# A change to a kernel

A Trainium2 kernel in raw Bass. Each change is traced through the code before it is run; then its result is given, and at the end why.

## The inputs

From the reference program:

~~~python
D_MODEL = 2048
BATCH = 1
SEQ = 256
DEPTH = 2
DIFF_HEADS = 8
DIFF_QK_DIM = 64
DIFF_V_DIM = 128
DIFF_WIDTH = DIFF_HEADS * DIFF_V_DIM
MLA_HEADS = 8
MLA_Q_RANK = 512
MLA_KV_RANK = 512
MLA_NOPE_DIM = 128
MLA_ROPE_DIM = 64
MLA_V_DIM = 128
MLA_WIDTH = MLA_HEADS * MLA_V_DIM
MIX_WIDTH = DIFF_WIDTH + MLA_WIDTH
IN_SIZES = (
    DIFF_HEADS * 2 * DIFF_QK_DIM,
    DIFF_HEADS * 2 * DIFF_QK_DIM,
    DIFF_WIDTH,
    DIFF_WIDTH,
    MLA_Q_RANK,
    MLA_KV_RANK,
    MLA_ROPE_DIM,
    MLA_WIDTH,
)
IN_WIDTH = sum(IN_SIZES)
ROPE_THETA = 10000.0
NUM_BUCKETS = 32
MAX_DISTANCE = 128
BLOCK_Q = 128
EPS = 1e-6
NEG_INF = -1e30
DEPTH_2 = 1
SSM_HEAD_DIM = 64
SSM_HEADS = D_MODEL // SSM_HEAD_DIM
D_SSM = SSM_HEADS * SSM_HEAD_DIM
SSM_GROUPS = 8
HEADS_PER_GROUP = SSM_HEADS // SSM_GROUPS
D_STATE = 128
CONV_WIDTH = 4
SSD_CHUNK = 128
D_XBC = D_SSM + 2 * SSM_GROUPS * D_STATE
ATT_HEAD_DIM = 128
ATT_HEADS = D_MODEL // ATT_HEAD_DIM
D_ATT = ATT_HEADS * ATT_HEAD_DIM
def setup_inputs(seed=0):
    out = dict(first_inputs(seed))
    for name, value in second_inputs(seed + 1).items():
        if name != "x":
            out[name + "_2"] = value
    return out
def setup_inputs(seed=0):
    import zlib
    import numpy as np
    out = dict(_drawn_inputs(seed))
    spreads = {}
    factors = {'diff_subln_g': 5.012, 'mla_q_norm_g': 8.0, 'mla_kv_norm_g': 8.0, 'conv_b_2': 5.491}
    for name, (base, spread) in spreads.items():
        noise = np.random.default_rng([zlib.crc32(name.encode()), seed]).standard_normal(out[name].shape)
        drawn = base * np.exp(spread * noise) if base else spread * noise
        out[name] = __import__('jax').numpy.asarray(drawn.astype(out[name].dtype))
    for name, factor in factors.items():
        out[name] = (out[name] * factor).astype(out[name].dtype)
    return out
~~~

## The kernel

This version passes the check below. Parts that the changes do not touch are left out, as marked.

~~~python
import math
from contextlib import ExitStack, contextmanager
import concourse.bass as bass
from concourse import mybir
F32 = mybir.dt.float32
F32R = mybir.dt.float32r
ALU = mybir.AluOpType
ACT = mybir.ActivationFunctionType
ET = mybir.EngineType
AX = mybir.AxisListType
P = 128
D = 2048
S = 256
T = S // P
DEPTH = 2
UNIT = 512
KC = 2
CHUNK = KC * UNIT
RING = 4
KT = D // P
UC = KT // KC
# ... lines 22 to 24 left out
DH, DQK, DV = 8, 64, 128
MH, NOPE, ROPE, MV = 8, 128, 64, 128
QR = KVR = 512
W_IN = 6208
SH, SG, HPG, SN = 32, 8, 4, 128
HD = 64
# ... lines 31 to 40 left out
B_PRE, B_MLP, B_SSM, B_CW, B_CB, B_DTB, B_AL, B_DS = 0, 16, 32, 48, 176, 208, 240, 272
B_N = 304
class Mark:
    def __init__(self, sem, n, frames):
        self.sem, self.n, self.frames = sem, n, frames
class Marks:
    def __init__(self, nc, plan):
        self.nc, self.plan, self.stack = nc, plan, []
        self.count, self.named = {}, {}
        self.eng = {"pe": nc.tensor, "act": nc.scalar, "dve": nc.vector, "pool": nc.gpsimd,
                    "sp": nc.sync}
        self.handle = {}
    def add(self, name, handle, start=0):
        self.handle[name], self.count[name] = handle, start
    def stride(self, frame, sem):
        return self.plan.get((frame, sem), 0)
    @contextmanager
    def loop(self, name, n, carry=()):
        for eng, names in carry:
            for m in names:
                if m in self.named:
                    self.wait(eng, self.named[m])
        start = dict(self.count)
        with self.nc.Fori(0, n, engines=(ET.PE, ET.Activation, ET.DVE, ET.Pool)) as i:
            frame = {"name": name, "var": i, "n": n, "live": True, "marks": {}}
            self.stack.append(frame)
            yield i
            self.stack.pop()
            frame["live"] = False
        for s in self.count:
            self.plan[(name, s)] = self.count[s] - start[s]
            self.count[s] = start[s] + n * (self.count[s] - start[s])
        for k, m in frame["marks"].items():
            self.plan[(name, "last", k)] = (m.sem, m.n)
    def done(self, ins, sem, name=None, by=1):
        ins.then_inc(self.handle[sem], by)
        self.count[sem] += by
        return self.keep(name, Mark(sem, self.count[sem], list(self.stack)))
    def keep(self, name, m):
        if name:
            self.named[name] = m
            for f in self.stack:
                f["marks"][name] = m
        return m
    def value(self, sem, n, frames, back=None):
        v = n
        for f in frames:
            st = self.stride(f["name"], sem)
            if f["live"]:
                k = f["var"]
                v = v + (k * st if st else 0)
                if f is back:
                    assert not self.plan.get("real") or n - st > 0, (sem, n, st)
# ... lines 94 to 97 left out
    def wait_value(self, eng, sem, v, alone=True):
        self.eng[eng].wait_ge(self.handle[sem], v)
        if alone and not isinstance(v, int):
            self.eng[eng].sem_inc(self.handle["holder_" + eng])
    def wait(self, eng, m):
        if m is not None:
            self.wait_value(eng, m.sem, self.value(m.sem, m.n, m.frames))
    def wait_last(self, eng, name):
# ... lines 106 to 110 left out
        last = self.plan.get((f["name"], "last", name))
        if last is None:
            return self.wait(eng, self.named.get(name))
        sem, n = last
        self.wait_value(eng, sem, self.value(sem, n, list(self.stack), back=f))
def build(nc, plan, x, layer_c, w_in, w_uq, w_ukv, w_out, rel_table, block_c, rows_c, w_in_2,
          w_out_2, w_up, w_down, c_ident, c_tri, c_mask, c_bucket, c_rope, out):
    with ExitStack() as ctx:
        def sb(name, shape, dt=F32):
            return ctx.enter_context(nc.sbuf_tensor(name, shape, dt))
        def sem(name):
            return ctx.enter_context(nc.semaphore(name))
        M = Marks(nc, plan)
        pe, act, dve, pool, sp = nc.tensor, nc.scalar, nc.vector, nc.gpsimd, nc.sync
        wait, done, last, keep = M.wait, M.done, M.wait_last, M.keep
        raw = sb("raw", [P, RING, CHUNK])
        w_hi = sb("w_hi", [P, RING, CHUNK], F32R)
        w_lo = sb("w_lo", [P, RING, CHUNK], F32R)
        a_hi = sb("a_hi", [P, KT, S], F32R)
        a_lo = sb("a_lo", [P, KT, S], F32R)
        b_hi = sb("b_hi", [P, 2 * GT, S], F32R)
        b_lo = sb("b_lo", [P, 2 * GT, S], F32R)
        xres = sb("xres", [P, T, D])
        ident = sb("ident", [P, P])
# ... lines 135 to 139 left out
        bc = sb("bc", [P, B_N])
        ARENA = 21 * 1024
        arena = sb("arena", [P, ARENA])
        stat = sb("stat", [P, 128])
        def cut(at, *shape):
            n = 1
            for v in shape:
                n *= v
            assert at + n <= ARENA, (at, n)
            ap = arena[:, at:at + n]
            if len(shape) == 2:
                return ap.rearrange("p (a b) -> p a b", b=shape[1])
            if len(shape) == 3:
                return ap.rearrange("p (a b c) -> p a b c", b=shape[1], c=shape[2])
            return ap
        pg = ctx.enter_context(nc.psum_tensor("pg", [P, 2, 2, 512], F32))
        pa = ctx.enter_context(nc.psum_tensor("pa", [P, 4, 512], F32))
        bias_dram = nc.dram_tensor("bias_scratch", (P, DH, 512), F32, kind="Internal").ap()
        for e in ("pe", "act", "dve", "pool"):
            M.add(e, sem(f"progress_{e}"), CREDIT)
            M.eng[e].sem_inc(M.handle[e], CREDIT)
        for e in ("pe", "act", "dve", "pool", "sp"):
            M.handle["holder_" + e] = sem(f"holder_{e}")
        landed = [sem(f"landed{s}") for s in range(RING)]
        M.add("rounded", sem("rounded"))
        M.add("split", sem("split"), RING)
        dve.sem_inc(M.handle["split"], RING)
        M.add("used", sem("used"))
        M.count["unit"] = 0
        M.add("out_a", sem("out_a"), 2)
        M.add("out_v", sem("out_v"), 2)
        act.sem_inc(M.handle["out_a"], 2)
# ... lines 172 to 177 stand in the diff
        def stream():
            c = [0]
            def load(src, n, k, base):
                s = c[0] % RING
                num = base + c[0]
                M.wait_value("sp", "split", num + 1)
                dst = raw[:, s, 0:k * n].rearrange("p (k n) -> p k n", k=k)
                sp.dma_start(dst, src.rearrange("(k p) n -> p k n", p=P)).then_inc(landed[s], 32)
# ... lines 186 to 194 left out
            with sp.Fori(0, DEPTH) as l:
# ... lines 196 to 205 left out
                def low_rank(w, c0, cn, h0, hn):
                    for j in range(2):
                        s = c[0] % RING
                        M.wait_value("sp", "split", lb + c[0] + 1)
                        for k in range(KC):
                            dst = raw[:, s, k * UNIT:(k + 1) * UNIT].rearrange("p (h c) -> p h c", h=hn)
                            r0 = (j * KC + k) * P
                            sp.dma_start(dst, w[r0:r0 + P, h0:h0 + hn, c0:c0 + cn]).then_inc(
# ... lines 214 to 255 left out
            for j in range(RING):
                s = (c[0] + j) % RING
                M.wait_value("sp", "split", c[0] + j + 1)
                sp.dma_start(raw[:, s, :].rearrange("p (k n) -> p k n", k=KC),
                             w_down[0:KC * P, 0:UNIT].rearrange("(k p) n -> p k n", p=P)).then_inc(
# ... lines 261 to 264 left out
        def split_next():
            s = M.count["rounded"] % RING
            M.count[f"landed{s}"] += 32
            M.wait_value("act", f"landed{s}", here(f"landed{s}"), alone=False)
            if chunk_no[0]:
                M.wait_value("act", "used", here("used"), alone=False)
            done(act.copy(w_hi[:, s, :], raw[:, s, :]), "rounded")
            M.wait_value("dve", "rounded", here("rounded"), alone=False)
# ... lines 273 to 275 left out
        def host(steps):
            hosted["at"], hosted["steps"] = 0, steps
            for f in steps.get(-1, ()):
                f()
        def multiply(emit):
            s = M.count["used"] % RING
            M.wait_value("pe", "split", here("used") + RING + 1, alone=False)
# ... lines 283 to 288 left out
        def column_chunk(s, k0, par, first, final, a0):
            ins = None
            for kk in range(KC):
                for f in range(4):
                    wh = w_hi[:, s, kk * UNIT + f * P:kk * UNIT + (f + 1) * P]
                    wl = w_lo[:, s, kk * UNIT + f * P:kk * UNIT + (f + 1) * P]
                    o = pg[:, par, f // 2, (f % 2) * S:(f % 2 + 1) * S]
                    ah, al = a_hi[:, a0 + k0 + kk, :], a_lo[:, a0 + k0 + kk, :]
                    for n, (l, r) in enumerate(((wh, ah), (wh, al), (wl, ah))):
                        ins = pe.matmul(o, l, r, start=(first and kk == 0 and f % 2 == 0 and n == 0),
# ... lines 299 to 304 stand in the diff
                wh, wl = w_hi[:, s, kk * n:(kk + 1) * n], w_lo[:, s, kk * n:(kk + 1) * n]
                for t in range(T):
                    ah = (act_hi or a_hi)[:, a0 + k0 + kk, t * P:(t + 1) * P]
                    al = (act_lo or a_lo)[:, a0 + k0 + kk, t * P:(t + 1) * P]
                    for m, (l, r) in enumerate(((ah, wh), (ah, wl), (al, wh))):
                        ins = pe.matmul(pg[:, par, t, 0:n], l, r,
                                        start=(first and kk == 0 and m == 0),
                                        stop=(final and kk == kc - 1 and m == 2))
            return ins
        def unit(kind, evac, chunks=UC, a0=0, n=UNIT, kc=KC, hi=None, lo=None, after=None):
            par = M.count["unit"] % 2
            M.wait_value("pe", "out_a", here("unit") + 1)
            M.wait_value("pe", "out_v", here("unit") + 1)
            for j in range(chunks):
# ... lines 319 to 324 stand in the diff
                multiply(emit)
            M.count["unit"] += 1
            complete = Mark("used", M.count["used"], list(M.stack))
            wait("act", complete)
            wait("dve", complete)
            a, v = evac(par)
            done(v, "out_v")
            done(a or after(), "out_a")
# ... lines 333 to 341 left out
        def fence(engines=("pe", "act", "dve", "pool"), on=("pe", "act", "dve", "pool"), gemm=True):
            for e in engines:
                for o in on + (("used", "out_a", "out_v") if gemm else ()):
                    M.wait_value(e, o, here(o))
        def rstd(ss, dst, width):
            n = ss.shape[1]
            m = done(dve.tensor_scalar(ss, ss, 1.0 / width, EPS, ALU.mult, ALU.add), "dve")
            wait("pool", m)
            return done(pool.tensor_tensor(dst, ss, cvals[:, 1:2].to_broadcast([P, n]), ALU.pow), "pool")
        def transposer(src, a0, gain=None, diag=None, banks=(0, 1, 2, 3), free=None):
            def turn(kp):
                b = banks[kp % len(banks)]
                last("pe", f"bank{b}")
                for kk in range(2):
                    for t in range(T):
                        k = 2 * kp + kk
                        o = pa[:, b, kk * S + t * P:kk * S + (t + 1) * P]
                        if diag is None:
                            ins = pe.transpose(o, src(t)[:, k * P:(k + 1) * P], ident[:, :])
                        else:
                            ins = pe.matmul(o, src(t)[:, k * P:(k + 1) * P], diag(t), start=True,
                                            stop=True)
                m = done(ins, "pe")
                wait("act", m)
                wait("dve", m)
                if free:
                    free(kp)
                if gain is None:
                    dst_h = a_hi[:, a0 + 2 * kp:a0 + 2 * kp + 2, :]
                    dst_l = a_lo[:, a0 + 2 * kp:a0 + 2 * kp + 2, :]
                    ps = pa[:, b, :].rearrange("p (k s) -> p k s", k=2)
                    h = done(act.copy(dst_h, ps), "act")
                    wait("dve", h)
                    return done(dve.tensor_tensor(dst_l, ps, dst_h.bitcast(F32), ALU.subtract), "dve",
                                f"bank{b}")
                for kk in range(2):
                    k = 2 * kp + kk
                    h = done(act.activation(a_hi[:, a0 + k, :], pa[:, b, kk * S:(kk + 1) * S], ACT.Copy,
                                            scale=gain[:, k:k + 1]), "act")
                wait("dve", h)
                for kk in range(2):
                    k = 2 * kp + kk
                    m = done(dve.scalar_tensor_tensor(a_lo[:, a0 + k, :], pa[:, b, kk * S:(kk + 1) * S],
                                                      gain[:, k:k + 1], a_hi[:, a0 + k, :].bitcast(F32),
                                                      ALU.mult, ALU.subtract), "dve", f"bank{b}")
                return m
            return turn
        def feed(turn, n, ahead=3):
            marks = {}
            def bring(kp):
                marks[kp] = turn(kp)
            steps = {k: [] for k in range(-1, n)}
            for kp in range(n):
                steps[max(kp - ahead, -1)].append(lambda kp=kp: bring(kp))
            for kp in range(n):
                steps[kp - 1].append(lambda kp=kp: wait("pe", marks[kp]))
            return steps
        def square_sums(srcs, tmps, ss):
            for i, (src, tmp) in enumerate(zip(srcs, tmps)):
                if i % 2 == 0:
                    a = done(act.activation(tmp, src, ACT.Square, accum_out=ss[:, i:i + 1]), "act")
                else:
# ... lines 404 to 423 stand in the diff
                last("pool", "scored")
                last("pool", "maxed")
                box["staged"] = stage()
            def score_step():
# ... lines 428 to 441 left out
                for mm in range(maps):
                    for i, (a, b, _) in enumerate(ROWS):
                        k = 2 * mm + i
                        m = done(act.activation(sc[e][:, mm, a:b], sc[e][:, mm, a:b], ACT.Exp,
                                                bias=neg[:, k:k + 1], accum_out=den[:, k:k + 1]), "act")
# ... lines 447 to 449 left out
            def turn_step():
                wait("pe", box["weighed"])
                last("pe", "pt_copied")
                for b in range(3):
                    ins = pe.transpose(pa[:, 2, b * P:(b + 1) * P], box["tile"][:, b * P:(b + 1) * P],
                                       ident[:, :])
                m = done(ins, "pe", f"turned{e}")
                wait("act", m)
                last("act", "applied")
                box["pt"] = done(act.copy(pt, pa[:, 2, 0:3 * P]), "act", "pt_copied")
# ... lines 460 to 466 stand in the diff
                m = done(pe.matmul(o[:, 1, :], pt[:, 2 * P:3 * P], v(1), start=False, stop=True), "pe",
                         "applied")
                if turned is not None:
                    last("dve", "out_turned")
# ... lines 471 to 483 stand in the diff
            steps = {-1: [heads[0][0]]}
            for i, (h, when) in enumerate(zip(heads, at)):
                for rank, slot in enumerate(when, 1):
                    fs = steps.setdefault(slot, [])
# ... lines 488 to 495 left out
        bias = cut(19456, DH, S)
        vec = cut(1024, DH, 512)
        diags = cut(18176, 4, P)
        rope = sb("rope", [P, T, 2, ROPE])
        vecs = bias_dram.rearrange("p h j -> (p h j)")
        skew = bass.AP(tensor=vecs.tensor, offset=vecs.offset + P - 1,
                       ap=[[DH * 512 - 1, P], [512, DH], [1, S]])
        for dst, src in ((bucket[0:33, :], c_bucket), (table[0:32, :], rel_table)):
            act.dma_start(dst, src).then_inc(M.handle["ld_table"], 16)
        M.count["ld_table"] = 2 * 16
        sp.dma_start(ident[:, :], c_ident).then_inc(M.handle["ld_x"], 16)
        for t in range(T):
            sp.dma_start(xres[:, t, :], x[t * P:(t + 1) * P, :]).then_inc(M.handle["ld_x"], 16)
        M.count["ld_x"] = 3 * 16
        for dst, src in ((tri[:, :], c_tri), (masks[:, :, :], c_mask), (bc[:, :], block_c),
                         (rope[:, :, :, :], c_rope)):
            act.dma_start(dst, src).then_inc(M.handle["ld_const"], 16)
# ... lines 513 to 516 left out
        M.wait_value("pe", "ld_table", M.count["ld_table"])
        wait("pe", m_tab)
        vmarks = {}
        for h in range(DH):
            if h >= 4:
                wait("pe", vmarks[h - 4])
            m = done(pe.matmul(pa[:, h % 4, :], table[0:33, h:h + 1].to_broadcast([33, P]),
                               bucket[0:33, :], start=True, stop=True), "pe")
# ... lines 525 to 536 stand in the diff
        for e in ("act", "dve"):
            wait(e, m)
        tok = cut(0, T, 8 * UNIT)
        qkT = cut(8 * 1024, 16, S)
# ... lines 541 to 546 stand in the diff
        q_s, k_s, b_st = (cut(16640 + S * i, S) for i in range(3))
        sc = [cut(17408, 2, 3 * P), cut(14 * 1024, 2, 3 * P)]
        w_s = cut(18176, 3 * P)
        pt_s = cut(18560, 3 * P)
# ... lines 551 to 562 stand in the diff
            for e in ("act", "dve"):
                M.wait_value(e, "ld_layer", here("ld_layer"))
            for i in range(2):
                m = done(dve.tensor_tensor_reduce(lamt[:, i, :], lc[:, C_LAM + 128 * i:C_LAM + 128 * i + 64],
                                                  lc[:, C_LAM + 128 * i + 64:C_LAM + 128 * i + 128], 1.0,
# ... lines 568 to 577 left out
            for i in range(4):
                unit("col", copy_cols(lambda half: qkT[:, 4 * i + 2 * half:4 * i + 2 * half + 2, :]))
            host({})
            for e in ("act", "dve", "pool"):
                M.wait_value(e, "ld_bias", M.count["ld_bias"])
                M.wait_value(e, "ld_const", M.count["ld_const"])
# ... lines 584 to 592 stand in the diff
            fence(("dve",))
            for t in range(T):
                za = tok[:, t, 1024:2048].rearrange("p (h v) -> p h v", h=DH)
                g = lc[:, C_SUB:C_SUB + DV].unsqueeze(1).to_broadcast([P, DH, DV])
                m = done(dve.scalar_tensor_tensor(za, za, lc[:, C_INIT + 1:C_INIT + 2], g,
                                                  ALU.mult, ALU.mult), "dve")
            wait("dve", m)
            def diff_head(h, e):
# ... lines 601 to 604 left out
                def score():
                    for mm in range(2):
                        r = slice(mm * DQK, (mm + 1) * DQK)
                        pe.matmul(pa[:, mm, 0:P], q_s[r, 0:P], k_s[r, 0:P], start=True, stop=True)
                        ins = pe.matmul(pa[:, mm, P:3 * P], q_s[r, P:S], k_s[r, 0:S], start=True,
# ... lines 610 to 625 left out
                def finish(_, o, rec, m, rm):
                    ss, rs = stat[:, 80:82], stat[:, 82:84]
# ... lines 628 to 635 left out
                    for t in range(T):
                        m = done(dve.scalar_tensor_tensor(og[:, t, :], o[:, t, :], rs[:, t:t + 1],
                                                          tok[:, t, bass.ds(h * DV + 1024, DV)],
                                                          ALU.mult, ALU.mult), "dve")
                    return m
# ... lines 641 to 647 stand in the diff
                for e in range(2):
                    unit("row", copy_rows(lambda t: tok[:, t, bass.ds(u * (2 * UNIT) + (2048 + e * UNIT),
                                                                      UNIT)]))
            host({})
            fence()
            norm_diag([tok[:, t, 2048 + UNIT * i:2048 + UNIT * (i + 1)] for i in range(2) for t in range(T)],
                      [tmp[:, t, UNIT * i:UNIT * (i + 1)] for i in range(2) for t in range(T)], QR)
# ... lines 655 to 661 stand in the diff
            host(steps)
            unit("row", copy_rows(lambda t: tok[:, t, 2048:2048 + UNIT]), chunks=2, a0=0)
            host({})
            fence(("dve",), on=())
# ... lines 666 to 688 left out
            def turn_roped():
# ... lines 690 to 696 left out
                for t in range(T):
                    ins = pe.transpose(pa[:, 2, t * P:(t + 1) * P], krd[:, t, :], ident[:, :])
# ... lines 699 to 704 left out
            host({3: [lambda: [wait("pe", m) for m in latent_kv]], 7: [turn_roped]})
            for i in range(4):
                unit("col", copy_cols(lambda half: qkT[:, 4 * i + 2 * half:4 * i + 2 * half + 2, :]),
                     chunks=2, a0=4 * (i // 2))
# ... lines 709 to 715 left out
            def latent_head(hp, e):
# ... lines 717 to 721 left out
                def score():
                    k_h = flat(qkT[:, bass.ds(hp * 4 + (MH + e), 1), :])
                    for (a, b, _), qc, nk in zip(ROWS, (slice(0, P), slice(P, S)), (P, S)):
                        pe.matmul(pa[:, 0, a:b], q_s[:, qc], k_h[:, 0:nk], start=True, stop=False)
                        ins = pe.matmul(pa[:, 0, a:b], b_st[r, qc], krT[r, 0:nk], start=False, stop=True)
# ... lines 727 to 746 left out
            fence(("pe",), gemm=False)
            with M.loop("out_diff", 2) as u:
                host(schedule([latent_head(u, e) for e in range(4)],
                              [(0, 2, 3, 4), (1, 3, 4, 5), (3, 5, 6, 7), (4, 6, 7, 7)]))
                for e in range(2):
# ... lines 752 to 781 stand in the diff
            unit("col", copy_cols(lambda half: qkT2[:, 4 * e + 2 * half:4 * e + 2 * half + 2, :]))
        host({})
        with M.loop("qk2", 3) as u:
            for e in range(2):
                unit("col", copy_cols(lambda half: qkT2[:, bass.ds(u * 8 + (8 + 4 * e + 2 * half), 2), :]))
# ... lines 787 to 808 left out
        with M.loop("z", 2) as u:
            host(schedule([dilated_head(u, e) for e in range(8)],
                          [(k, min(k + 2, 15), min(k + 3, 15)) for k in (0, 2, 4, 6, 8, 10, 11, 13)]))
            for e in range(2):
                unit("row", copy_rows(lambda t: z[:, t, bass.ds(u * (2 * UNIT) + e * UNIT, UNIT)]))
        host({})
        fence(("act", "dve", "pool"))
# ... lines 816 to 825 stand in the diff
        dtf = dt.rearrange("p t h -> p (t h)")
        dA = cut(A + 4 * n2, T, SH)
        acs = cut(A + 5 * n2, 3, SH)
        aneg = cut(A + 7 * n2, SH)
        def chain(ins):
# ... lines 831 to 849 left out
        chain(dve.tensor_tensor(v1, v1, s1, ALU.mult))
        chain(dve.tensor_scalar(dtf, dtf, 0.0, None, ALU.max))
        chain(dve.scalar_tensor_tensor(dtf, v1, 2.0, dtf, ALU.mult, ALU.add))
        m = chain(dve.scalar_tensor_tensor(dA, dt, -1.0, aneg.unsqueeze(1).to_broadcast([P, T, SH]),
                                           ALU.mult, ALU.mult))
# ... lines 855 to 860 stand in the diff
                     "pe")
            wait("dve", m)
            done(dve.tensor_copy(acs[:, 0, :], pa[:, 3, 0:SH]), "dve")
            chain(dve.tensor_copy(acs[:, 2, :], pa[:, 3, SH:2 * SH]))
            done(dve.tensor_tensor(acs[:, 1, :], acs[:, 0, :], pa[:, 3, 2 * SH:3 * SH], ALU.subtract),
# ... lines 866 to 886 left out
        def silu_tiles(u, e):
            wait("act", Mark("out_v", M.count["out_v"], list(M.stack)))
# ... lines 889 to 894 left out
        def turn_x(i):
            def step():
# ... lines 897 to 901 left out
                for kk in range(2):
                    for t in range(T):
                        ins = pe.transpose(pa[:, b, (t * 2 + kk) * P:(t * 2 + kk + 1) * P],
                                           xbc[:, 2 * i + kk, t * P:(t + 1) * P], ident[:, :])
                wait("act", done(ins, "pe"))
# ... lines 907 to 909 left out
        steps = {2 + 2 * i: [turn_x(i)] for i in range(8)}
        steps[19] = [dt_sums]
        last_unit = 3 * UC
        def tile_free(kp):
            M.wait_value("act", "used", M.count["used"])
        turn_y = transposer(lambda t: v2t[:, t, :], 0, banks=(2, 3), free=tile_free)
        for kp in range(UC):
            steps.setdefault(last_unit + kp, []).append(lambda kp=kp: turn_y(kp))
# ... lines 918 to 925 stand in the diff
        da_s = cut(G + 640, T, HPG)
        ac_s = cut(G + 656, 3, HPG)
        dec = cut(G + 1024, HPG, 3 * P)
        xdt = cut(G + 2560, T, HPG, HD)
# ... lines 930 to 936 stand in the diff
                last("pool", "scored")
                last("pool", "decayed")
                done(pool.tensor_copy(b_s, flat(xbc[:, bass.ds(g + 16, 1), :])), "pool")
                done(pool.tensor_copy(da_s, dA[:, :, bass.ds(g * HPG, HPG)]), "pool")
                box["staged"] = done(pool.tensor_copy(ac_s, acs[:, :, bass.ds(g * HPG, HPG)]), "pool")
            def score():
# ... lines 943 to 953 left out
                for r in range(HPG):
                    for t in range(T):
                        ins = pe.matmul(pa[:, 1 + r // 2, (r % 2) * S + t * P:(r % 2) * S + (t + 1) * P],
# ... lines 957 to 981 left out
            def apply():
# ... lines 983 to 985 left out
                for r in range(HPG):
# ... lines 987 to 989 left out
                    ins = pe.matmul(o[1], dec[:, r, 2 * P:3 * P], xdt[:, 1, r, :], start=False, stop=True)
# ... lines 991 to 995 left out
                zg = z[:, :, bass.ds(g * (HPG * HD), HPG * HD)]
                m = done(dve.tensor_tensor(yb, yb, zg, ALU.mult), "dve")
                wait("act", m)
                for t in range(T):
                    last("act", "junk")
                    m = done(act.activation(ysq, yb[:, t, :], ACT.Square, accum_out=stat[:, 28 + t:29 + t]),
                             "act", "junk")
                wait("dve", m)
# ... lines 1004 to 1011 stand in the diff
                d = [dst[:, t, bass.ds(u * (2 * UNIT) + e * UNIT, UNIT)] for t in range(T)]
                if not add:
                    return act.copy(d[0], pg[:, par, 0, :]), dve.tensor_copy(d[1], pg[:, par, 1, :])
# ... lines 1015 to 1053 stand in the diff
                             lambda t: diags[:, t, :]), UC))
        h_t = cut(0, 2, 2, UNIT)
        def up(b):
            def evac(par):
                for i in range(2):
# ... lines 1059 to 1084 left out
            for b in range(2):
                up(1 - b)
                down(b, f"down{b}")
        fence(("pe",), gemm=False)
        up(1)
# ... lines 1090 to 1096 stand in the diff
    return M.plan
def _rope_consts(np):
    pos = np.arange(S, dtype=np.float32)
    inv = (1.0 / (10000.0 ** (np.arange(0, ROPE, 2, dtype=np.float32) / ROPE))).astype(np.float32)
# ... lines 1101 to 1123 left out
    return np.stack([causal, dil], axis=1).astype(np.float32)
def kernel(**inputs):
# ... lines 1126 to 1129 left out
    def cols(v):
        return v.reshape(-1, P).T
    def rows(v):
# ... lines 1133 to 1159 left out
    for real in (False, True):
        plan["real"] = real
        nc = bacc.Bacc("TRN2", target_bir_lowering=False, num_devices=1)
        args = {k: nc.dram_tensor(f"in_{k}", v.shape, mybir.dt.from_np(v.dtype),
                                  kind="ExternalInput").ap() for k, v in arrays.items()}
# ... lines 1165 to 1168 left out
~~~

## The check

Each version is built for the chip and then run in the instruction-level simulator with its race detector on. The run must end, and the outputs must be finite and agree with the reference within bounds. A version can fail by a data race, a semaphore race, a deadlock, NaN or inf, wrong values, a read of memory that it has not written, or a refusal by the build. The simulator fills memory that was never written with NaN and refuses most reads of bytes that still belong to an earlier tile. The race detector takes semaphore waits and drains, with what follows from them, as order. Queue order serves between TensorE's matmuls and transposes, except in the row-tile case below; on another engine it does not order a compute instruction's write after an earlier compute instruction's read, whatever the distance. It also counts as data races, when nothing orders them, two engines on one PSUM bank and 32-partition quadrant, reads included; two matmuls from different row tiles of one tiling mode into one bank and quadrant; and two Pool instructions in which different Q7 cores both read or both write the same 16 partitions, the cores being counted from each operand's start partition. A wait on an engine's compute instruction covers its earlier compute instructions. Most reads of SBUF or PSUM bytes last written under another tensor's name are refused, padding included.

## Change 1, to the kernel above

~~~diff
--- before.py
+++ after.py
@@ -172,6 +172,7 @@
         dve.sem_inc(M.handle["out_v"], 2)
         for n in ("ld_x", "ld_table", "ld_const", "ld_layer", "ld_bias"):
             M.add(n, sem(n))
+        vec_out = sem("vec_out")
         stored = sem("stored")
         def here(name):
             return M.value(name, M.count[name], M.stack)
@@ -299,6 +300,15 @@
                                         stop=(final and kk == KC - 1 and n == 2),
                                         skip_group_check=True)
             return ins
+        def narrow_chunk(s, k0, par, first, final, n, kc):
+            ins = None
+            for kk in range(kc):
+                wh, wl = w_hi[:, s, kk * n:(kk + 1) * n], w_lo[:, s, kk * n:(kk + 1) * n]
+                ah, al = a_hi[:, k0 + kk, :], a_lo[:, k0 + kk, :]
+                for m, (l, r) in enumerate(((wh, ah), (wh, al), (wl, ah))):
+                    ins = pe.matmul(pg[0:n, par, 0, 0:S], l, r, start=(first and kk == 0 and m == 0),
+                                    stop=(final and kk == kc - 1 and m == 2))
+            return ins
         def row_chunk(s, k0, par, first, final, a0, act_hi=None, act_lo=None, n=UNIT, kc=KC):
             ins = None
             for kk in range(kc):
@@ -319,6 +329,9 @@
                 if kind == "col":
                     def emit(s):
                         return column_chunk(s, j * kc, par, j == 0, j == chunks - 1, a0)
+                elif kind == "narrow":
+                    def emit(s):
+                        return narrow_chunk(s, j * kc, par, j == 0, j == chunks - 1, n, kc)
                 else:
                     def emit(s):
                         return row_chunk(s, j * kc, par, j == 0, j == chunks - 1, a0, hi, lo, n, kc)
@@ -404,20 +417,48 @@
                     v = done(dve.tensor_tensor_reduce(tmp, src, src, 1.0, 0.0, ALU.mult, ALU.add,
                                                       ss[:, i:i + 1]), "dve")
             return a, v
+        parts = stat[:, 0:2 * T * 2].rearrange("p (t i) -> p t i", t=T)
+        def square_part(srcs, tmps, i):
+            M.wait_value("act", "out_v", here("out_v"))
+            for t in range(T):
+                m = done(act.activation(tmps[t], srcs[t], ACT.Square, accum_out=parts[:, t, i:i + 1]), "act",
+                         "parts")
+            return m
+        def sum_parts():
+            last("dve", "parts")
+            two = stat[:, 12:16].rearrange("p (t i) -> p t i", t=T)
+            ss = stat[:, 8:10].rearrange("p (t i) -> p t i", t=T)
+            wait("dve", done(dve.tensor_tensor(two, parts[:, :, 0:2], parts[:, :, 2:4], ALU.add), "dve"))
+            wait("dve", done(dve.tensor_tensor(ss, two[:, :, 0:1], two[:, :, 1:2], ALU.add), "dve"))
+            return stat[:, 8:10]
+        def diag_of(ready, n=T):
+            wait("dve", ready)
+            for i in range(n):
+                m = done(dve.tensor_scalar(diags[:, i, :], ident[:, :], stat[:, 40 + i:41 + i], None,
+                                           ALU.mult), "dve")
+            return m
         def norm_diag(srcs, tmps, width):
             n = len(srcs)
-            ss, rs = stat[:, 32:32 + n], stat[:, 40:40 + n]
-            for m in square_sums(srcs, tmps, ss):
-                wait("dve", m)
-            wait("dve", rstd(ss, rs, width))
-            for i in range(n):
-                m = done(dve.tensor_scalar(diags[:, i, :], ident[:, :], rs[:, i:i + 1], None, ALU.mult),
-                         "dve")
-            wait("pe", m)
+            for m in square_sums(srcs, tmps, stat[:, 32:32 + n]):
+                wait("dve", m)
+            wait("pe", diag_of(rstd(stat[:, 32:32 + n], stat[:, 40:40 + n], width), n))
+        def scaled_halves(ops, tmps):
+            done(dve.memset(parts, 0.0), "dve", "parts")
+            for t in range(T):
+                for i in range(1 + t):
+                    n = D // (1 + t)
+                    cols = slice(i * n, (i + 1) * n)
+                    m = done(ops(t, cols), "dve")
+                    last("act", "parts")
+                    wait("act", m)
+                    done(act.activation(tmps[t][:, cols], xres[:, t, cols], ACT.Square,
+                                        accum_out=parts[:, t, i:i + 1]), "act", "parts")
+            wait("pe", diag_of(rstd(sum_parts(), stat[:, 40:42], D)))
         ROWS = ((0, P, P), (P, 3 * P, 0))
         def head(e, stage, score, maps, mask, scale, weights, pt, v, finish, turned=None, dest=None):
             base = 64 + 32 * e
             n = 2 * maps
+            ot = pa[:, 1, 0:S] if maps == 1 else pa[:, 3, S:2 * S]
             mx, neg, den, rec = (stat[:, base + n * i:base + n * (i + 1)] for i in range(4))
             box = {}
             def stage_step():
@@ -460,7 +501,8 @@
             def apply_step():
                 wait("pe", box["pt"])
                 last("pe", "finished")
-                last("pe", "moved")
+                if maps == 2:
+                    last("pe", "moved")
                 o = pa[:, 3, 0:2 * P].rearrange("p (t v) -> p t v", t=2)
                 pe.matmul(o[:, 0, :], pt[:, 0:P], v(0), start=True, stop=True)
                 pe.matmul(o[:, 1, :], pt[:, P:2 * P], v(0), start=True, stop=False)
@@ -471,13 +513,14 @@
                 box["finished"] = keep("finished", finish(e, o, rec, m, box["rec"]))
             def move_step():
                 wait("pe", box["finished"])
+                last("pe", "moved")
                 for t in range(T):
-                    ins = pe.transpose(pa[:, 3, S + t * P:S + (t + 1) * P], turned[:, t, :], ident[:, :])
+                    ins = pe.transpose(ot[:, t * P:(t + 1) * P], turned[:, t, :], ident[:, :])
                 m = done(ins, "pe", "out_turned")
                 wait("act", m)
-                m = done(act.copy(dest[0], pa[:, 3, S:2 * S]), "act")
-                wait("dve", m)
-                done(dve.tensor_tensor(dest[1], pa[:, 3, S:2 * S], dest[0].bitcast(F32), ALU.subtract),
+                m = done(act.copy(dest[0], ot), "act")
+                wait("dve", m)
+                done(dve.tensor_tensor(dest[1], ot, dest[0].bitcast(F32), ALU.subtract),
                      "dve", "moved")
             return stage_step, score_step, turn_step, apply_step, move_step
         def schedule(heads, at):
@@ -525,12 +568,6 @@
             e, fn = (("act", act.copy), ("dve", dve.tensor_copy))[h % 2]
             wait(e, m)
             vmarks[h] = done(fn(vec[:, h, :], pa[:, h % 4, :]), e)
-        for h in (DH - 2, DH - 1):
-            wait("sp", vmarks[h])
-        sp.dma_start(bias_dram, vec[:, :, :]).then_inc(M.handle["ld_bias"], 16)
-        M.wait_value("sp", "ld_bias", 16)
-        sp.dma_start(bias[:, :, :], skew).then_inc(M.handle["ld_bias"], 16)
-        M.count["ld_bias"] = 32
         stream()
         for e in ("pe", "act", "dve"):
             M.wait_value(e, "ld_x", M.count["ld_x"])
@@ -541,6 +578,7 @@
         qrT = cut(12 * 1024, 4, S)
         krT = cut(13 * 1024, S)
         kr = cut(13 * 1024 + 256, T, ROPE)
+        kr_f = cut(13 * 1024 + 768, S)
         krd = cut(13 * 1024 + 512, T, 2 * ROPE)
         tmp = cut(8 * 1024, T, D)
         rt = cut(14 * 1024, T, 1152)
@@ -551,12 +589,19 @@
         og = cut(18944, T, P)
         junk = cut(19200, P)
         lamt = cut(19200, 2, 64)
-        def next_layer(l):
+        gain_f = cut(14 * 1024, D)
+        def load_layer(l):
             M.wait_value("pool", "dve", here("dve"))
             pool.dma_start(lc[:, :], layer_c[bass.ds(l * P, P), :]).then_inc(M.handle["ld_layer"], 16)
             M.count["ld_layer"] += 16
-            norm_diag([xres[:, t, :] for t in range(T)], [tmp[:, t, :] for t in range(T)], D)
-        next_layer(0)
+        load_layer(0)
+        norm_diag([xres[:, t, :] for t in range(T)], [tmp[:, t, :] for t in range(T)], D)
+        for h in (DH - 2, DH - 1):
+            wait("act", vmarks[h])
+        act.dma_start(bias_dram, vec[:, :, :]).then_inc(vec_out, 16)
+        pool.wait_ge(vec_out, 16)
+        pool.dma_start(bias[:, :, :], skew).then_inc(M.handle["ld_bias"], 16)
+        M.count["ld_bias"] = 16
         for _ in range(RING):
             split_next()
         with M.loop("layer", DEPTH) as l:
@@ -584,9 +629,9 @@
             with M.loop("v_za", 2) as u:
                 for e in range(2):
                     unit("row", copy_rows(lambda t: tok[:, t, bass.ds(u * (2 * UNIT) + e * UNIT, UNIT)]))
-            unit("row", lambda par: (act.copy(kr[:, 0, :], pg[:, par, 0, 0:ROPE]),
-                                     dve.tensor_copy(kr[:, 1, :], pg[:, par, 1, 0:ROPE])),
+            unit("narrow", lambda par: (act.copy(kr_f[0:ROPE, :], pg[0:ROPE, par, 0, 0:S]), dve.nop()),
                  chunks=2, n=ROPE, kc=KT // 2)
+            kr_there = Mark("out_a", M.count["out_a"], list(M.stack))
             fence(("act", "pool"), on=())
             for t in range(T):
                 m = done(act.activation(tok[:, t, 1024:2048], tok[:, t, 1024:2048], ACT.Silu), "act")
@@ -641,7 +686,8 @@
                 return head(0, stage, score, 2, b_st, DQK ** -0.5, weights, pt_s,
                             lambda t: tok[:, t, bass.ds(h * DV, DV)], finish, og,
                             (flat(b_hi[:, bass.ds(h, 1), :]), flat(b_lo[:, bass.ds(h, 1), :])))
-            fence(("pe",), gemm=False)
+            for b in range(4):
+                last("pe", f"bank{b}")
             with M.loop("c_zb", 2) as u:
                 host(schedule([diff_head(u * 4 + e, e) for e in range(4)],
                               [(0, 3, 4, 6), (4, 7, 8, 10), (7, 10, 11, 13), (11, 14, 15, 15)]))
@@ -655,7 +701,15 @@
             turn_c = [transposer(lambda t, i=i: tok[:, t, 2048 + UNIT * i:2048 + UNIT * (i + 1)], 4 * i,
                                  lc[:, gc:gc + 4], lambda t, i=i: diags[:, 2 * i + t, :],
                                  banks=(2 * i, 2 * i + 1)) for i, gc in ((0, C_QG), (1, C_KVG))]
+            def turn_kr():
+                wait("pe", kr_there)
+                for t in range(T):
+                    ins = pe.transpose(pa[:, 3, t * ROPE:(t + 1) * ROPE], kr_f[0:ROPE, t * P:(t + 1) * P],
+                                       ident[0:ROPE, 0:ROPE])
+                wait("act", done(ins, "pe"))
+                done(act.copy(kr, pa[:, 3, 0:T * ROPE].rearrange("p (t c) -> p t c", t=T)), "act", "bank3")
             steps = feed(turn_c[0], 2)
+            steps[0].insert(0, turn_kr)
             latent_kv = []
             steps[0].append(lambda: latent_kv.append(turn_c[1](0)))
             steps[1].append(lambda: latent_kv.append(turn_c[1](1)))
@@ -752,30 +806,36 @@
                     unit("row", add_x(u, e), chunks=UC // 2, hi=b_hi, lo=b_lo)
             host({})
             fence(("pe",), gemm=False)
-            with M.loop("out_latent", 2) as u:
+            fence(("pool",), gemm=False)
+            pool.dma_start(gain_f, rows_c[0:P, :]).then_inc(M.handle["ld_layer"], 16)
+            M.count["ld_layer"] += 16
+            for u in range(2):
                 for e in range(2):
                     unit("row", add_x(u, e), chunks=UC // 2, a0=8)
+                    i = 2 * u + e
+                    if i < 3:
+                        square_part([xres[:, t, i * UNIT:(i + 1) * UNIT] for t in range(T)],
+                                    [tmp[:, t, i * UNIT:(i + 1) * UNIT] for t in range(T)], i)
             fence()
-            next_layer(l + 1)
+            load_layer(l + 1)
+            square_part([xres[:, t, 3 * UNIT:] for t in range(T)], [tmp[:, t, 3 * UNIT:] for t in range(T)], 3)
+            wait("pe", diag_of(rstd(sum_parts(), stat[:, 40:42], D)))
         rows = cut(18 * 1024, D)
         def load_row(i):
             M.wait_value("pool", "dve", here("dve"))
             pool.dma_start(rows, rows_c[i * P:(i + 1) * P, :]).then_inc(M.handle["ld_layer"], 16)
             M.count["ld_layer"] += 16
-        load_row(0)
         tmp2 = cut(8 * 1024, T, D)
         xt, st = [xres[:, t, :] for t in range(T)], [tmp2[:, t, :] for t in range(T)]
         M.wait_value("dve", "ld_layer", here("ld_layer"))
-        for t in range(T):
-            m = done(dve.scalar_tensor_tensor(xres[:, t, :], xres[:, t, :], stat[:, 40 + t:41 + t], rows,
-                                              ALU.mult, ALU.mult), "dve")
-            if t == 0:
-                wait("act", m)
-        wait("dve", m)
         z = cut(0, T, D)
         qkT2 = cut(4 * 1024, 32, S)
         v2t = cut(12 * 1024, T, D)
-        norm_diag(xt, st, D)
+        done(dve.tensor_copy(stat[:, 42:44], stat[:, 40:42]), "dve")
+        wait("dve", Mark("dve", M.count["dve"], []))
+        scaled_halves(lambda t, c: dve.scalar_tensor_tensor(xres[:, t, c], xres[:, t, c],
+                                                            stat[:, 42 + t:43 + t], gain_f[:, c],
+                                                            ALU.mult, ALU.mult), st)
         host(feed(transposer(lambda t: xres[:, t, :], 0, bc[:, B_PRE:B_PRE + KT],
                              lambda t: diags[:, t, :]), UC))
         for e in range(2):
@@ -816,10 +876,17 @@
         for t in range(T):
             done(act.activation(z[:, t, :], z[:, t, :], ACT.Silu), "act")
         dt = cut(16 * 1024, T, SH)
-        unit("row", lambda par: (act.copy(dt[:, 0, :], pg[:, par, 0, 0:SH]),
-                                 dve.tensor_copy(dt[:, 1, :], pg[:, par, 1, 0:SH])),
+        dt_f = cut(16896, S)
+        unit("narrow", lambda par: (act.copy(dt_f[0:SH, :], pg[0:SH, par, 0, 0:S]), dve.nop()),
              chunks=1, n=SH, kc=KT)
-        fence(("act", "dve"), on=())
+        fence(("pe",), on=())
+        for t in range(T):
+            ins = pe.transpose(pa[:, 3, t * SH:(t + 1) * SH], dt_f[0:SH, t * P:(t + 1) * P],
+                               ident[0:SH, 0:SH])
+        m = done(ins, "pe")
+        wait("dve", m)
+        m = done(dve.tensor_copy(dt, pa[:, 3, 0:T * SH].rearrange("p (t c) -> p t c", t=T)), "dve", "bank3")
+        wait("dve", m)
         A = 16 * 1024 + 64
         n2 = T * SH
         v1, v2, s1, s2 = (cut(A + n2 * i, n2) for i in range(4))
@@ -855,6 +922,7 @@
         summed_dt = m
         def dt_sums():
             wait("pe", summed_dt)
+            last("pe", "bank3")
             pe.matmul(pa[:, 3, 0:SH], tri[:, :], dA[:, 0, :], start=True, stop=True)
             pe.matmul(pa[:, 3, SH:2 * SH], tri[:, :], dA[:, 1, :], start=True, stop=True)
             m = done(pe.matmul(pa[:, 3, 2 * SH:3 * SH], ones[:, :], dA[:, 0, :], start=True, stop=True),
@@ -918,8 +986,13 @@
         host(steps)
         for u in (2, 3):
             for e in range(2):
+                if (u, e) == (3, 1):
+                    fence(("pool",), on=("pe", "act", "dve"))
                 unit("col", conv(u, e), after=lambda: silu_tiles(u, e))
         host({})
+        for b in range(4):
+            last("pe", f"bank{b}")
+        last("pool", "bank3")
         G = 12 * 1024
         b_s = cut(G, S)
         c_m = cut(G + 256, 3 * P)
@@ -930,7 +1003,7 @@
         yb = cut(G + 3072, T, HPG * HD)
         ysq = cut(G + 3584, HPG * HD)
         mix = cut(4 * 1024, T, D)
-        def scan_group(g):
+        def scan_group(g, e):
             x_g = xs[:, :, bass.ds(g * (HPG * HD), HPG * HD)].rearrange("p t (r c) -> p t r c", r=HPG)
             box = {}
             def stage():
@@ -1004,8 +1077,9 @@
                 m = rstd(stat[:, 28:30], stat[:, 30:32], HPG * HD)
                 wait("dve", m)
                 for t in range(T):
-                    done(dve.tensor_scalar(zg[:, t, :], yb[:, t, :], stat[:, 30 + t:31 + t], None,
-                                           ALU.mult), "dve", "gated")
+                    m = done(dve.tensor_scalar(zg[:, t, :], yb[:, t, :], stat[:, 30 + t:31 + t], None,
+                                               ALU.mult), "dve", "gated")
+                keep(f"gated{e}", m)
             return stage, score, apply
         def put(dst, u, e, add):
             def evac(par):
@@ -1015,39 +1089,38 @@
                 done(dve.tensor_tensor(d[0], d[0], pg[:, par, 0, :], ALU.add), "dve")
                 return act.nop(), dve.tensor_tensor(d[1], d[1], pg[:, par, 1, :], ALU.add)
             return evac
-        fence()
         with M.loop("out_att", 2) as u:
-            g4 = [scan_group(u * 4 + e) for e in range(4)]
+            g4 = [scan_group(u * 4 + e, e) for e in range(4)]
             host({-1: [g4[0][0]], 0: [g4[0][1], g4[1][0]], 4: [g4[0][2], g4[1][1], g4[2][0]],
                   8: [g4[1][2], g4[2][1], g4[3][0]], 11: [g4[2][2]], 12: [g4[3][1]], 15: [g4[3][2]]})
             for e in range(2):
                 unit("row", put(mix, u, e, False))
         host({})
-        fence()
+        fence(("pool",))
         load_row(1)
-        host(feed(transposer(lambda t: z[:, t, :], 0, bc[:, B_SSM:B_SSM + KT]), UC))
-        for u in range(2):
-            for e in range(2):
-                unit("row", put(mix, u, e, True))
+        turn_z = transposer(lambda t: z[:, t, :], 0, bc[:, B_SSM:B_SSM + KT], banks=(0, 1, 2))
+        last("pe", "decayed")
+        def turn_group(kp):
+            last("pe", f"gated{max(kp - 4, 0)}")
+            return turn_z(kp)
+        host(feed(turn_group, UC))
+        tmp3 = cut(12 * 1024, T, D)
+        def gained(i):
+            c = slice(i * UNIT, (i + 1) * UNIT)
+            square_part([mix[:, t, c] for t in range(T)], [tmp3[:, t, c] for t in range(T)], i)
+            wait("dve", Mark("out_v", M.count["out_v"], []))
+            for t in range(T):
+                done(dve.tensor_tensor(tmp2[:, t, c], mix[:, t, c], rows[:, c], ALU.mult), "dve")
+        M.wait_value("dve", "ld_layer", here("ld_layer"))
+        for i in range(D // UNIT):
+            unit("row", put(mix, i // 2, i % 2, True))
+            gained(i)
         host({})
-        fence()
-        def add_normed(src, i):
-            M.wait_value("dve", "ld_layer", here("ld_layer"))
-            for t in range(T):
-                done(dve.tensor_tensor(tmp2[:, t, :], src[:, t, :], rows, ALU.mult), "dve")
-                m = done(act.activation(tmp3[:, t, :], src[:, t, :], ACT.Square,
-                                        accum_out=stat[:, t:t + 1]), "act")
-            wait("dve", m)
-            wait("dve", rstd(stat[:, 0:2], stat[:, 2:4], D))
-            ms = [done(dve.scalar_tensor_tensor(xres[:, t, :], tmp2[:, t, :], stat[:, 2 + t:3 + t],
-                                                xres[:, t, :], ALU.mult, ALU.add), "dve")
-                  for t in range(T)]
-            return ms
-        tmp3 = cut(12 * 1024, T, D)
-        ms = add_normed(mix, 1)
-        wait("act", ms[0])
-        wait("dve", ms[1])
-        norm_diag(xt, st, D)
+        m = rstd(sum_parts(), stat[:, 42:44], D)
+        wait("dve", m)
+        scaled_halves(lambda t, c: dve.scalar_tensor_tensor(xres[:, t, c], tmp2[:, t, c],
+                                                            stat[:, 42 + t:43 + t], xres[:, t, c],
+                                                            ALU.mult, ALU.add), st)
         done(dve.memset(mix, 0.0), "dve")
         load_row(2)
         host(feed(transposer(lambda t: xres[:, t, :], 0, bc[:, B_MLP:B_MLP + KT],
@@ -1090,7 +1163,16 @@
         down(0, "down_last0")
         down(1, "down_last1")
         fence()
-        for t, m in enumerate(add_normed(mix, 2)):
+        M.wait_value("dve", "ld_layer", here("ld_layer"))
+        for t in range(T):
+            done(dve.tensor_tensor(tmp2[:, t, :], mix[:, t, :], rows, ALU.mult), "dve")
+            m = done(act.activation(tmp3[:, t, :], mix[:, t, :], ACT.Square, accum_out=stat[:, t:t + 1]),
+                     "act")
+        wait("dve", m)
+        wait("dve", rstd(stat[:, 0:2], stat[:, 2:4], D))
+        for t in range(T):
+            m = done(dve.scalar_tensor_tensor(xres[:, t, :], tmp2[:, t, :], stat[:, 2 + t:3 + t],
+                                              xres[:, t, :], ALU.mult, ALU.add), "dve")
             wait("act", m)
             act.dma_start(out[t * P:(t + 1) * P, :], xres[:, t, :]).then_inc(stored, 16)
         act.wait_ge(stored, T * 16)
~~~

### Trace

1. The diff, in order.
 - `vec_out`: new semaphore.
 - `narrow_chunk`: weights stationary, output `pg[0:n, par, 0, 0:S]`.
 - `unit`: kind "narrow".
 - `parts`, `square_part`, `sum_parts`, `diag_of`, `scaled_halves`: stat 0:8, 8:10, 12:16, 40:44, and `diags`.
 - `head`: `ot` in bank 1 for `maps == 1`, and the "moved" wait shifted.
 - Bias DMAs: moved from SP to Act and Pool.
 - `kr_f`, `kr_there`, `turn_kr`: bank 3.
 - Fence before "c_zb": replaced by bank waits.
 - `gain_f` DMA, "out_latent" unrolled, `load_row(0)` removed.
 - `dt_f`: transposes into bank 3.
 - Scan and out_att: fences thinned, `gated{e}` kept.
 - Tail norms: rearranged.

2. Bias path. Does the store read finished `vec`? Act waits `vmarks[6]` and `vmarks[7]`, the last Act and DVE copies, and each covers its earlier ones. Pool waits `vec_out` at 16, the full count, and only then loads the skewed view. `ld_bias` totals 16 and the layer waits for 16. `vec` occupies words 1024..5120, the norm scratch starts at 8192, and `tok` is written only after the `ld_bias` wait. Closed.

3. `narrow_chunk` for kr: n=64, kc=8, j=0 and 1, so `a_hi` tiles 0..7 and 8..15. The weight slice ends at 512. For dt: n=32, kc=16, tiles 0..15, again 512. The output is 256 fp32 in one bank, 64 or 32 partitions, with `start` only on the first matmul. No second group opens there.

4. `dve.nop()` raises `out_v`. Could it stand in for an earlier evacuation? The Trainium skill's PSUM page warns that a sequencer nop is no completion signal for an earlier engine instruction. Here the DVE does not read this PSUM unit, so no DVE read depends on it. A wait for the total count after kr needs the earlier copy's own increment too. The first c_zb unit waits for the count after the last v_za unit, which an early nop could meet only if increments left program order. The stated check treats an instruction's wait as covering earlier ones, so this stays a small residual doubt. dt's nop follows a DVE fence.

5. kr memory: krT 13312..13568, kr 13568..13696, krd 13824..14080, kr_f 14080..14336, sc[1] from 14336. No overlap. `turn_kr` waits `out_a`, transposes [64,128] twice into 128 columns of bank 3, and Act copies them out under "bank3". `turn_c[1](1)`, at step 1, waits for that mark. The full fence before `norm_diag` clears bank 3's older readers. The later `fence(("dve",), on=())` waits on `out_a`, raised by an Act copy behind this one, so the DVE sees kr. Rope consumers are in omitted lines.

6. Heads. For latent heads, score uses bank 0, turn bank 2, output bank 3, and the moved transpose bank 1. `last("pe", "moved")` now precedes the bank 1 write; the DVE waits for Act before reading it. Bank 3 is protected by "finished". With `maps == 2` both waits remain, on an older mark, so no cycle.

7. Before "c_zb", does PE still see V? V is read by apply, slot 6 at the earliest; the first unit has waited `out_a`/`out_v` through the last v_za unit. Four bank waits cover the transposer readers. `w_s` overlays `diags`, but its writer follows a PE score that follows the diag matmuls. Closed.

8. `gain_f` 14336..16384 overlays rt and sc[1]. Pool fences on PE, Act, DVE and Pool first. `ld_layer` counts: start 16, plus 32 per layer, so the second layer waits for 48 and the tail for 80. Both DMAs in flight are demanded in full. v2t is rewritten only after PE waited on the DVE diagonals that follow the gain reads.

9. Partial sums. In layers, i=0..3 for two t fill eight columns; `two` adds pairs and `ss` adds those. Act waits `out_v` before each square. `tmp` overlays qkT, whose PE and Pool readers precede `used`. In `scaled_halves` the memset leaves t=0 with one part and t=1 with two, so the sums are right. The copy to stat 42:44 precedes Pool rewriting 40:42, because `rstd` waits for a later DVE mark.

10. dt_f is 16896..17152. A=16448, so acs is 16768..16864 and `aneg = cut(A + 448, SH)` is 16896..16928: an overlap. Does aneg's writer wait for the PE transposes that read dt_f? The DVE does, by `wait("dve", m)`; an Act writer would need a DVE or PE mark first. The Act fence is gone, but it covered only gemm semaphores. aneg's write is in omitted lines, so this cannot be decided in print. bank 3 itself: `fence(("pe",), on=())` covers the last DVE and Act readers by `out_v`/`out_a`, and `dt_sums` waits for "bank3".

11. Scan. turn_y occupies slots 24..31, inside unit (3,1), with kp=7 in bank 3. `last("pool", "bank3")` therefore orders Pool's writes at 12288 after all v2t reads. B tiles 16..23 and acs, from step 19, precede the Pool fence at (3,1). Score group 0 reads C tile 24, made in unit (3,0), and the first out_att unit waits for that evacuation. Groups 4..7 run in the second trip, later still.

12. After the scan, kp equals group number. kp=0..4 wait `gated0` of the last trip, group 4; kp=7 waits `gated3`, group 7. Bank 3 is left out of `banks`. Banks 0..2 rest on "decayed" and on apply's own dependence on the decayed products, partly omitted. Act's writes to mix reach the DVE through turn_z's `wait("dve", h)`. tmp3 squares wait `out_v`, after yb's DVE reads. Tail products in tmp2 are overwritten by Act only after the DVE op is waited for.

13. Weighing: no printed line fails. The riskiest new access is dt_f under aneg, closed only for the DVE by `wait("dve", m)`; an early Act Exp would be a data race. The forecast is a pass, with a data race as the main alternative.

Verdict before the run: it passes the check (chance of passing: 67 in 100).

### Result

The version failed with a semaphore race.

~~~text
SemaphoreRace: DVE (I-3747) increments semaphore 117:out_v from 10 to 11 and is not ordered after PE (I-3890)'s wait for it >= 10, which can be met by DVE (I-3645) (incremented it to 10) and also by this update: on hardware the wait may pass after either.
~~~

## Trying a fix

Step 4's residual doubt is the fault. With `out_v` starting at 2, four column and four "v_za" units reach 10 (I-3645). The kr unit's `dve.nop()` makes it 11 (I-3747), while the first "c_zb" unit's PE wait (I-3890) asks for 10. DVE must first wait for 10.

~~~diff
--- before.py
+++ after.py
@@ -630,4 +630,5 @@
                 for e in range(2):
                     unit("row", copy_rows(lambda t: tok[:, t, bass.ds(u * (2 * UNIT) + e * UNIT, UNIT)]))
+            M.wait_value("dve", "out_v", here("out_v"))
             unit("narrow", lambda par: (act.copy(kr_f[0:ROPE, :], pg[0:ROPE, par, 0, 0:S]), dve.nop()),
                  chunks=2, n=ROPE, kc=KT // 2)
~~~

The DVE wait for 10 is met only by the last "v_za" evacuation, so the nop's increment comes after every increment that PE's wait counts. The wait changes no count and depends on work already issued, so it brings no deadlock. The dt nop already follows a DVE fence on `out_v`. The main remaining risk is a fault hidden by this one, above all `aneg` written over `dt_f` in left-out lines. Chance of passing: 70 in 100.

The patched version passed the check.

The run confirms the cure in the simulator; the patched version was not run on a chip. DVE now waits for its last "v_za" copy before the nop, so the added order is only what the nop lacked. No part of the change is given up, and DVE merely cannot reach the nop before that copy is complete. A full-count PE wait on `out_v` before "c_zb" would also keep PE off a bank that the DVE still reads. The run reported nothing on `aneg` over `dt_f`, whose forecast rested on left-out lines.

## Why change 1 failed

The Trainium skill's PSUM page decides it: a nop's increment does not signal completion of earlier engine work. Before the change a real `dve.tensor_copy` evacuated this unit, and `fence(("pe",), gemm=False)` put later DVE work before PE's wait.

On a chip the guarantee is really missing: matmuls could enter a bank the DVE still reads. The 48 matmuls in between make a visible error unlikely; not run.

The trace in hindsight. Step 4 went wrong in its weighing. It found the pair and the page's warning, then wrote "which an early nop could meet only if increments left program order" and "this stays a small residual doubt". That exception is what the page describes for a sequencer instruction behind an engine instruction. The rule that a wait covers earlier instructions was stretched to a nop without a check. Its remark that the DVE does not read this unit missed the point: the DVE read of the last "v_za" unit is what the wait protects.

Step 7 then leaned on the same wait, "the first unit has waited `out_a`/`out_v` through the last v_za unit", and closed the removed fence. The `bank{b}` marks come from earlier transposes and order none of these copies. Step 7 also misplaced apply: `schedule` numbers the slots from `score`, so the first head's (0, 3, 4, 6) puts apply at slot 4 and move at slot 6. Both come after the first unit's wait, so this slip did not decide the result. Step 13's "no printed line fails" is false because of the race.

The second suspicion, `dt_f` under `aneg` in step 10, keeps the same addresses in the patched version and was not reported there.

To carry over. When an evacuation becomes a nop that raises a counting semaphore, list every wait for a count that does not include the nop. Unless the nop's increment is ordered after the wait, or after the increments that the wait counts, or the waiting engine already knows those increments from an earlier wait, it can stand in for one of them before the preceding engine instruction on that queue finishes. Check especially where the change also removes a fence between that nop and the next such wait.
